# A change to a kernel

A Trainium2 kernel in raw Bass. Each change is traced through the code before it is run; then its result is given, and at the end why.

## The inputs

From the reference program:

~~~python
D_MODEL = 1024
BATCH = 1
SEQ = 128
DEPTH = 2
DEC_BATCH = 1
DEC_SEQ = 512
PAST_LEN = 128
GRID_W = 64
HEAD_DIM = 64
N_RET_HEADS = 8
N_NA_HEADS = 8
RET_WIDTH = N_RET_HEADS * HEAD_DIM
NA_WIDTH = N_NA_HEADS * HEAD_DIM
MIX_WIDTH = RET_WIDTH + NA_WIDTH
IN_WIDTH = 4 * RET_WIDTH + 3 * NA_WIDTH
D_FF = 2816
CONV_W = 3
CHUNK = 128
NA_KH_MAX = 8
NA_KW = 16
NA_QB = 16
NA_KB = 2 * NA_KW
ATTN_QBLOCK = 128
ROPE_BASE = 10000.0
EPS = 1e-6
NEG_INF = -1e9
kernel_name = "hymba_retention_natten_prefix_dit"
_drawn_inputs = setup_inputs
def setup_inputs(seed: int = 0) -> dict:
    key = jax.random.key(seed)
    ks = jax.random.split(key, 24)
    f32 = jnp.float32
    def nrm(k, shape, scale):
        return scale * jax.random.normal(k, shape, f32)
    decay_base = jnp.log(jnp.power(2.0, 5.0 + jnp.arange(N_RET_HEADS, dtype=f32)) - 1.0)
    return {
        'x_prompt': nrm(ks[0], (BATCH, SEQ, D_MODEL), 1.0),
        'x_sample': nrm(ks[1], (DEC_BATCH, DEC_SEQ, D_MODEL), 1.0),
        'c': nrm(ks[2], (DEC_BATCH, D_MODEL), 1.0),
        'cache_na_k': nrm(ks[3], (DEC_BATCH, DEPTH, PAST_LEN, N_NA_HEADS, HEAD_DIM), 1.0),
        'cache_na_v': nrm(ks[4], (DEC_BATCH, DEPTH, PAST_LEN, N_NA_HEADS, HEAD_DIM), 1.0),
        'state_ret_fwd': nrm(ks[5], (DEC_BATCH, DEPTH, N_RET_HEADS, HEAD_DIM, HEAD_DIM), 0.5),
        'state_ret_bwd': nrm(ks[6], (DEC_BATCH, DEPTH, N_RET_HEADS, HEAD_DIM, HEAD_DIM), 0.5),
        'c_ctx': nrm(ks[7], (D_MODEL,), 1.0),
        'ada_w': nrm(ks[8], (DEPTH, D_MODEL, 6 * D_MODEL), 0.5 * D_MODEL ** -0.5),
        'ada_b': nrm(ks[9], (DEPTH, 6 * D_MODEL), 0.02),
        'g_pre_mix': 1.0 + nrm(ks[10], (DEPTH, D_MODEL), 0.05),
        'g_post_mix': 1.0 + nrm(ks[11], (DEPTH, D_MODEL), 0.05),
        'g_pre_ffn': 1.0 + nrm(ks[12], (DEPTH, D_MODEL), 0.05),
        'g_post_ffn': 1.0 + nrm(ks[13], (DEPTH, D_MODEL), 0.05),
        'w_in': nrm(ks[14], (DEPTH, D_MODEL, IN_WIDTH), D_MODEL ** -0.5),
        'ret_decay_fwd': decay_base + nrm(ks[15], (DEPTH, N_RET_HEADS), 0.1),
        'ret_decay_bwd': decay_base + nrm(ks[16], (DEPTH, N_RET_HEADS), 0.1),
        'na_rpb': nrm(ks[17], (DEPTH, N_NA_HEADS, 2 * NA_KH_MAX - 1, 2 * NA_KW - 1), 0.5),
        'w_out': nrm(ks[18], (DEPTH, MIX_WIDTH, D_MODEL), MIX_WIDTH ** -0.5),
        'w_up': nrm(ks[19], (DEPTH, D_MODEL, 2 * D_FF), D_MODEL ** -0.5),
        'conv_w': nrm(ks[20], (DEPTH, CONV_W, 2 * D_FF), CONV_W ** -0.5),
        'conv_b': nrm(ks[21], (DEPTH, 2 * D_FF), 0.02),
        'w_down': nrm(ks[22], (DEPTH, D_FF, D_MODEL), D_FF ** -0.5),
    }
def setup_inputs(seed=0):
    import zlib
    import numpy as np
    out = dict(_drawn_inputs(seed))
    spreads = {}
    factors = {'state_ret_fwd': 8.0, 'state_ret_bwd': 8.0, 'conv_b': 5.187}
    for name, (base, spread) in spreads.items():
        noise = np.random.default_rng([zlib.crc32(name.encode()), seed]).standard_normal(out[name].shape)
        drawn = base * np.exp(spread * noise) if base else spread * noise
        out[name] = jnp.asarray(drawn.astype(out[name].dtype))
    for name, factor in factors.items():
        out[name] = (out[name] * factor).astype(out[name].dtype)
    return out
~~~

## The kernel

This version passes the check below. Parts that the changes do not touch are left out, as marked.

~~~python
from contextlib import ExitStack
import numpy as np
import concourse.bass as bass
from concourse import mybir
F32 = mybir.dt.float32
F32R = mybir.dt.float32r
ACT = mybir.ActivationFunctionType
ALU = mybir.AluOpType
AX = mybir.AxisListType
P = 128
D = 1024
DEPTH = 2
# ... lines 13 to 15 left out
NT = TOK // P
# ... lines 17 to 118 left out
def build(nc, t):
    with ExitStack() as ctx:
# ... lines 121 to 230 left out
        bank = [ctx.enter_context(nc.psum_tensor(f"bank{i}", [P, 512], F32)) for i in range(8)]
# ... lines 232 to 303 left out
        mix_hi = counted("mix_hi", NT + GROUPS)
        mix_lo = counted("mix_lo", NT + GROUPS)
        na_s = counted("na_s", 2 * NPU)
        na_m = counted("na_m", 2 * NPU)
        na_e = counted("na_e", 2 * NPU)
        na_t = counted("na_t", 2 * NPU)
        na_p = counted("na_p", NPU)
        na_q = counted("na_q", NPU)
        na_av = counted("na_av", NPU)
        na_r = counted("na_r", GROUPS)
        na_c = counted("na_c", GROUPS)
        na_n = counted("na_n", GROUPS)
        gates_out = counted("gates_out", 16 * 4)
        gates_in = counted("gates_in", 16 * 5)
        y_done = counted("y_done", 4 * (NT - 1))
        y_sq = counted("y_sq", 4 * NT)
        y_copied = counted("y_copied", 2 * NT)
        y_base = counted("y_base", 2)
        post_std = counted("post_std", 2 * NT)
        post_rstd = counted("post_rstd", 2 * NT)
        post_y = counted("post_y", 2 * NT)
        x_half = sem("x_half")
        x_done = counted("x_done", 2 * NT, 2 * NT)
        tap_mid = counted("tap_mid", G_UP)
        tap_left = counted("tap_left", 2 * G_UP)
        conv_done = counted("conv_done", G_UP, 4)
        silu_done = counted("silu_done", KF)
        m_done = counted("m_done", KF, 2)
        mhi_done = counted("mhi_done", KF + KT_KEPT)
        mlo_done = counted("mlo_done", KF + KT_KEPT)
        gap_done = counted("gap_done", 1)
        pad_done = counted("pad_done", 1)
        s_sum_done = counted("s_sum_done", 4)
        s_hi_done = counted("s_hi_done", 4)
        s_lo_done = counted("s_lo_done", 4)
        t1_done = counted("t1_done", NSP)
        t2_done = counted("t2_done", NSP)
        t3_done = counted("t3_done", NSP)
        t4_done = counted("t4_done", NSP)
        blk_hi = counted("blk_hi", PROD * NSP)
        blk_lo = counted("blk_lo", 5 * NSP)
        blk_mm = counted("blk_mm", PROD * NSP)
        u1_done = counted("u1_done", NSP)
        c_sum = counted("c_sum", 5 * NSP)
        u4_done = counted("u4_done", NSP)
        c11_done = counted("c11_done", NSP)
        primed = sem("primed")
        gates = nc.dram_tensor("gates", [DEPTH, 2, 2, D], F32, kind="Internal").ap()
        na_v = nc.dram_tensor("na_v", [DEPTH, TOK, W], F32, kind="Internal").ap()
        block = ctx.enter_context(nc.Block())
        def at(s_, layer, n):
            return layer * PER[s_] + (n + PRIME[s_] + LEAD[s_])
        def full(s, layer):
            return raw_full[s % SLOTS], at(raw_full[s % SLOTS], layer, 16 * (s // SLOTS + 1))
        def freed(s, layer):
            return raw_free[s % SLOTS], at(raw_free[s % SLOTS], layer, s // SLOTS + 1)
        def stream_of(g):
            if g < W_OUT0:
                return stream_in(g // 4, g % 4)
            if g < W_UP0:
                return stream_out(g - W_OUT0)
            return g - W_UP0 + S_UP0 if g < W_DOWN0 else stream_down(g - W_DOWN0)
        halves = [(DH * (h % 2), h // 2) for h in range(H)]
        IN_BANKS = [(0, 4, 1, 5, 2), (3, 6, 0, 4, 1), (5, 2, 3, 6, 0), (5, 4, 6, 7, 0), (5, 4, 6, 7, 0)]
        DOWN_BANKS = IN_BANKS[0]
        def in_bank(b, tt):
            return IN_BANKS[b][tt]
        def qk_bank(b, tt):
            return in_bank(b, 3) if tt % 2 else 7
        qk_blocks = [0, 1]
        MIX_TILES = (1, 2, 3, 4, 0)
        MIX_BANKS = [7, 3, 7, 7, 7]
        KQ_BANKS = [(4, 5), (6, 7), (0, 1), (2, 3), (4, 5), (0, 1), (2, 3), (6, 7)]
        NA_S = [(0, 1), (2, 3)]
        NA_T = (4, 5)
        NA_O = (6, 7)
        RET_BANKS = (1, 2)
        RET_OUT = 3
        INC_BANKS = [1, 2, 3]
        ST_BANK = 3
        out_bank = [[0, 1, 2, 3, 4], [5, 6, 7, 4, 5]]
        FFN_TP = [(0, 1), (2, 3), (6, 7), (6, 7), (4, 5)]
        UP_BANKS = [(0, 4, 1, 5), (2, 6, 3, 7)]
        EARLY = 2
        def nth(i, e):
            return 2 * i + (e - PAIR0)
        def column_banks(i, e, g):
            a_, b_, c_, d_ = UP_BANKS[e]
            if i is None:
                return ((a_, b_), (c_, d_))[g] + (N0,)
            return ((b_, a_), (c_, d_))[g] + (HZ,)
        def pair_of(i, e):
            return e if i is None else 2 * i + e
        def after(i, e):
            return (i, 1) if e == 0 else (i + 1, 0)
        def spare(e):
            return m[:, KF - 1, 0:W] if e else t2_even[:]
        def block_source(n, e):
            a_, g_ = raw[:, 2 * e, :], raw[:, 2 * e + 1, :]
            return (a_[:, 0:W], spare(e), a_[:, 0:W], g_[:, 0:W], a_[:, W:2 * W], spare(e), g_[:, W:2 * W])[n]
        def block_of(w_, n):
            return w_[:, n // 2, n % 2 * W:(n % 2 + 1) * W]
        def pair_full(slot, i, layer):
            return raw_full[slot], at(raw_full[slot], layer, 16 * i + 16 * (S_UP0 // 4 + 1))
        def pair_freed(slot, i, layer):
            return raw_free[slot], at(raw_free[slot], layer, i + (S_UP0 // 4 + 1))
        def h_part(r, k):
            return h_all[:, HP * k:HP * (k + 1), HZ * r:HZ * (r + 1)]
        LEAD_TP = (3, 6)
        LEAD_ADA = 7
        MOD_DVE = [(0, 0), (0, 1), (1, 0), (1, 2), (1, 4)]
        MOD_ACT = [(0, 2), (0, 3), (0, 4), (1, 1), (1, 3)]
        def tp_banks(w, tt):
            return FFN_TP[tt] if w else ((3, 6, 7)[2 * tt % 3], (3, 6, 7)[(2 * tt + 1) % 3])
        @block.sync
        def _(sp_):
            def column(h, i):
                before = LEAD_COLS[0][i]
                if h and before in LEAD_PE:
                    sp_.wait_ge(lead_pe, LEAD_PE.index(before) + 1)
                elif h:
                    sp_.wait_ge(ada_part, LEAD_DVE.index(before) + 1)
                    sp_.wait_ge(lead_dve, LEAD_DVE.index(before) + 1)
                sp_.dma_start(lead[:, i, :], t["lead"][KD * h + i]).then_inc(lead_full[i], 16)
            def weight(g):
                sp_.wait_ge(raw_free[g], 1)
                sp_.dma_start(raw[:, g, :], t["stream"][g, 0:1, :, :].rearrange("o p n -> p (o n)")).then_inc(raw_full[g], 16)
            def tokens(tt):
                src = t["xs"][(tt - 1) * P:tt * P, :] if tt else t["xp"]
                sp_.dma_start(x[:, tt, :], src).then_inc(x_in[tt], 16)
            def stream(layer, first, last):
                with sp_.Fori(first, last) as r:
                    rnd = sp_.snap(r + layer * ROUNDS) if layer else r
                    for s in range(SLOTS):
                        src = t["stream"][s, bass.ds(rnd, 1), :, :].rearrange("o p n -> p (o n)")
                        sp_.wait_ge(raw_free[s], rnd + 1)
                        sp_.dma_start(raw[:, s, :], src).then_inc(raw_full[s], 16)
            sp_.dma_start(cond_row[0:P:32, :], t["cond"].rearrange("o (r n) -> (o r) n", r=4)).then_inc(cond_in, 16)
            sp_.dma_start(cond_T[:], t["cond_T"]).then_inc(cond_T_in, 16)
            for i in range(4):
                column(0, i)
            tokens(0)
            sp_.dma_start(ident[:], t["ident"]).then_inc(ident_in, 16)
            for i in range(4, KD):
                column(0, i)
            sp_.wait_ge(primed, 1)
            tokens(1)
            weight(0)
            sp_.dma_start(par[:], t["par"]).then_inc(gains_in, 16)
            weight(1)
            tokens(2)
            column(1, 0)
            column(1, 1)
            tokens(3)
            column(1, 2)
            column(1, 3)
            tokens(4)
            for i in range(4, KD):
                column(1, i)
            weight(2)
            weight(3)
            for dst, src in [(rope[:], t["rope"]), (dist[:], t["dist"]), (qpos[:], t["qpos"]),
                             (kpos[:], t["kpos"]), (masks[:], t["masks"])]:
                sp_.dma_start(dst, src).then_inc(const_in, 16)
            for layer in range(DEPTH):
                lay = slice(layer, layer + 1)
                for dst, src in [(dec[:, 0, :], t["dec_f"][lay].to_broadcast([P, H])),
# ... lines 471 to 587 left out
        def half_done(w, n, tt, layer):
            if tt < NT - 1:
                return y_done, at(y_done, layer, (NT - 1) * (2 * w + n) + tt + 1)
            last = W_DOWN0 + G_HALF * (n + 1) if w else W_OUT0 + 4 * (n + 1)
            return w_used, at(w_used, layer, last)
# ... lines 593 to 622 left out
        def _(act):
# ... lines 624 to 737 left out
            def tile_squares(w, n, tt, layer):
                b = DOWN_BANKS[tt] if w else out_bank[n][tt]
                i = 2 * NT * w + NT * n + tt
                act.wait_ge(*half_done(w, n, tt, layer))
                act.activation((sq_ffn if w else sq)[:, 0:W], bank[b][:], ACT.Square,
                               accum_out=ssq[:, n, tt:tt + 1]).then_inc(y_sq, 1)
                act.wait_ge(y_sq, at(y_sq, layer, i + 1))
# ... lines 745 to 904 left out
            for layer in range(DEPTH):
# ... lines 906 to 1089 left out
                with act.Fori(1, EARLY) as i:
# ... lines 1091 to 1098 left out
                with act.Fori(EARLY, NSP // 2) as i:
# ... lines 1100 to 1154 left out
        def _(dve):
# ... lines 1156 to 1328 left out
                weigh_scores(1, layer)
            def retention(layer):
                ada(ADA_FIRST + 12, layer)
                ada(ADA_FIRST + 13, layer)
                for c in range(3):
                    split_lo(20 + c, layer)
                    centre(c, layer)
                    weigh_scores(c + 2, layer)
                    if c < 2:
                        decay_queries(c + 2, layer)
                    if c:
                        ada(ADA_FIRST + 13 + c, layer)
                ada(ADA_FIRST + 16, layer)
                split_lo(23, layer)
                ada(ADA_FIRST + 17, layer)
                centre(3, layer)
                for col in range(ADA_FIRST + 18, ADA_FIRST + 21):
                    ada(col, layer)
                centre(NC, layer)
                group_sums(layer)
                split_lo(24, layer)
            def centre(i, layer):
                tt = (i + 1) % NT
                dve.wait_ge(*((ret_t, at(ret_t, layer, i + 1)) if i < NC else (ret_o, at(ret_o, layer, NT))))
                o = bank[RET_OUT][:].rearrange("p (h d) -> p h d", h=H)
                dve.tensor_reduce(gn[:, 0, tt, :], o, AX.X, ALU.add).then_inc(gn_sum, 1)
                dve.wait_ge(gn_sum, at(gn_sum, layer, 2 * i + 1))
                dve.tensor_scalar(gn[:, 1, tt, :], gn[:, 0, tt, :], -1.0 / DH, None, ALU.mult).then_inc(gn_sum, 1)
                dve.wait_ge(gn_sum, at(gn_sum, layer, 2 * i + 2))
                dve.tensor_tensor(vt[:, tt], o, gn[:, 1, tt, :].unsqueeze(2).to_broadcast([P, H, DH]),
                                  ALU.add).then_inc(gn_read, 1)
            def mix_low(ns, layer):
                for n in ns:
                    dve.wait_ge(mix_hi, at(mix_hi, layer, n + 1))
                    dst = (slice(None), slice(0, HP), toks(MIX_TILES[n]))
                    dve.tensor_tensor(aT_lo[dst], blk(bank[MIX_BANKS[n]][:]), aT_hi[dst].bitcast(F32),
                                      ALU.subtract).then_inc(mix_lo, 1)
            def na_weigh(i, layer):
                g, jb = PAIRS[i]
                if g < HP and jb == 0:
                    dve.wait_ge(bias_done, at(bias_done, layer, g + 1))
                dve.wait_ge(na_s, at(na_s, layer, 2 * i + 2))
                if i >= 2:
                    dve.wait_ge(na_t, at(na_t, layer, 2 * i - 2))
                for e in range(2):
                    src, n = bank[NA_S[i % 2][e]], width_of(PAIRS[i])
                    if g == HP:
                        dve.tensor_reduce(nmax[:, i % 2, e:e + 1], src[:, 0:P], AX.X, ALU.max,
                                          negate=True).then_inc(na_m, 1)
                    else:
                        c0 = keys_of(jb)[0]
                        dve.tensor_tensor_reduce(sp[:, i % 2, e, 0:n], src[:, 0:n], bias[:, 2 * g + e, c0:c0 + n],
                                                 -1.0, BIG, ALU.add, ALU.min, nmax[:, i % 2, e:e + 1]).then_inc(na_m, 1)
            def copy_transposed(u, layer):
                n = P * len(spans_of(PAIRS[u]))
                dve.wait_ge(na_t, at(na_t, layer, 2 * u + 2))
                if u >= 2:
                    dve.wait_ge(na_av, at(na_av, layer, u - 1))
                dve.tensor_copy(pt[:, u % 2, 1, 0:n], bank[NA_T[1]][:, 0:n]).then_inc(na_q, 1)
            def group_sums(layer):
                for i in range(NT):
                    tt = (i + 1) % NT
                    dve.wait_ge(gn_sq, at(gn_sq, layer, i + 1))
                    dve.tensor_reduce(gn[:, 2, tt, :], tm[:, tt, :].rearrange("p (h d) -> p h d", h=H), AX.X,
                                      ALU.add).then_inc(gn_step, 1)
            def group_norm(layer):
                for i in range(NT):
                    tt = (i + 1) % NT
                    n = NT + 2 * i
                    dve.wait_ge(gn_std, at(gn_std, layer, i + 1))
                    dve.reciprocal(gn[:, 3, tt, :], gn[:, 3, tt, :]).then_inc(gn_step, 1)
                    dve.wait_ge(gn_step, at(gn_step, layer, n + 1))
                    x3 = vt[:, tt]
                    dve.tensor_tensor(x3, x3, gn[:, 3, tt, :].unsqueeze(2).to_broadcast([P, H, DH]),
                                      ALU.mult).then_inc(gn_step, 1)
                    dve.wait_ge(gn_step, at(gn_step, layer, n + 2))
                    dve.tensor_tensor(sg[:, tt, :], vt[:, tt].rearrange("p h d -> p (h d)"), sg[:, tt, :], ALU.mult).then_inc(ret_done, 1)
            def last_tile(tt, layer):
                i = NT + tt
                if tt == 0:
                    dve.wait_ge(gates_in, at(gates_in, layer, 80))
                else:
                    dve.wait_ge(x_done, at(x_done, layer, i))
                dve.wait_ge(y_sq, at(y_sq, layer, 3 * NT + tt + 1))
                dve.tensor_tensor(zt[:], bank[DOWN_BANKS[tt]][:], gb_ffn[:, 0 if tt == 0 else 1, :], ALU.mult).then_inc(post_y, 1)
                dve.wait_ge(post_std, at(post_std, layer, i + 1))
                dve.reciprocal(rstd[:, tt:tt + 1], std[:, tt:tt + 1]).then_inc(post_rstd, 1)
                dve.wait_ge(post_rstd, at(post_rstd, layer, i + 1))
                dve.scalar_tensor_tensor(x[:, tt, 0:W], y_ffn[:, tt, :], rstd[:, tt:tt + 1], x[:, tt, 0:W],
                                         ALU.mult, ALU.add).then_inc(x_half, 1)
                dve.wait_ge(post_y, at(post_y, layer, i + 1))
                dve.scalar_tensor_tensor(x[:, tt, W:D], zt[:], rstd[:, tt:tt + 1], x[:, tt, W:D],
                                         ALU.mult, ALU.add).then_inc(x_done, 1)
            def post_tile(w, tt, layer):
                y = y_ffn if w else y_mix
                if w and tt == 0:
                    dve.wait_ge(gates_in, at(gates_in, layer, 80))
                c, i = (0 if tt == 0 else 1), NT * w + tt
                dve.wait_ge(post_std, at(post_std, layer, i + 1))
                dve.reciprocal(rstd[:, tt:tt + 1], std[:, tt:tt + 1]).then_inc(post_rstd, 1)
                dve.wait_ge(post_rstd, at(post_rstd, layer, i + 1))
                if tt:
                    dve.wait_ge(x_done, at(x_done, layer, i))
                src = bank[DOWN_BANKS[tt] if w else out_bank[1][tt]][:]
                dve.scalar_tensor_tensor(x[:, tt, 0:W], y[:, tt, :], rstd[:, tt:tt + 1], x[:, tt, 0:W],
                                         ALU.mult, ALU.add)
                dve.scalar_tensor_tensor(zt[:], src, rstd[:, tt:tt + 1], gb_ffn[:, c, :] if w else gb_mix[:, c, W:D],
                                         ALU.mult, ALU.mult).then_inc(post_y, 1)
                dve.wait_ge(post_y, at(post_y, layer, i + 1))
                dve.tensor_tensor(x[:, tt, W:D], x[:, tt, W:D], zt[:], ALU.add).then_inc(x_done, 1)
            def turn_ffn(layer):
                def weight(c):
                    split_lo(W_UP0 + c, layer)
                def root(tt):
                    row_scale(1, tt, layer)
                def mod_(tt):
                    modulate(1, tt, layer)
                post_tile(0, 0, layer)
                root(0)
                post_tile(0, 1, layer)
                root(1)
                mod_(0)
                post_tile(0, 2, layer)
                mod_(1)
                root(2)
                low(1, 0, layer)
                low(1, 1, layer)
                mod_(2)
                weight(0)
                low(1, 2, layer)
                weight(1)
                post_tile(0, 3, layer)
                post_tile(0, 4, layer)
                root(3)
                weight(2)
                weight(3)
                root(4)
                mod_(3)
                dve.wait_ge(norm_mod2, at(norm_mod2, layer, NT + 3))
                dve.tensor_tensor(s_sum[:, 0], h_part(0, 0), h_part(0, 1), ALU.add).then_inc(s_sum_done, 1)
                low(1, 3, layer)
                mod_(4)
                dve.wait_ge(norm_mod, at(norm_mod, layer, 2 * NT))
                dve.wait_ge(s_sum_done, at(s_sum_done, layer, 1))
                dve.tensor_tensor(s_sum[:, 1], s_sum[:, 0], h_part(1, 0), ALU.subtract).then_inc(s_sum_done, 1)
                low(1, 4, layer)
            def turn_mix(layer):
                def root(tt):
                    row_scale(0, tt, layer + 1)
                def mod_(tt):
                    modulate(0, tt, layer + 1)
                def lo(tt):
                    low(0, tt, layer + 1)
                def weight(q):
                    split_lo(q, layer + 1)
                mod_pre(layer + 1)
                weight(0)
                weight(1)
                post_tile(1, 0, layer)
                post_tile(1, 1, layer)
                root(0)
                post_tile(1, 2, layer)
                root(1)
                mod_(0)
                lo(0)
                weight(2)
                weight(3)
# ... lines 1496 to 1509 left out
            def first_half(w, layer):
                y, gb = (y_ffn, gb_ffn) if w else (y_mix, gb_mix)
                dve.wait_ge(gates_in, at(gates_in, layer, 48 if w else 16))
                for tt in range(NT):
                    dve.wait_ge(y_sq, at(y_sq, layer, 2 * NT * w + tt + 1))
                    dve.tensor_tensor(y[:, tt, :], bank[DOWN_BANKS[tt] if w else tt][:], gb[:, 1 if tt else 0, 0:W], ALU.mult).then_inc(y_copied, 1)
                dve.wait_ge(y_sq, at(y_sq, layer, 2 * NT * w + NT))
# ... lines 1517 to 1606 left out
            for layer in range(DEPTH):
# ... lines 1608 to 1776 left out
                with dve.Fori(1, EARLY) as i:
# ... lines 1778 to 1793 left out
                with dve.Fori(EARLY, NSP // 2) as i:
# ... lines 1795 to 1857 left out
        def _(pe):
# ... lines 1859 to 1862 left out
            def norm_transposes(w, tt, layer):
                i = NT * w + tt
                pe.wait_ge(norm_x, at(norm_x, layer, i + 1))
                for half, b in enumerate(tp_banks(w, tt)):
# ... lines 1867 to 1870 left out
                    elif tt < 2:
                        pe.wait_ge(y_copied, at(y_copied, layer, 2 * tt + half + 1))
                        pe.wait_ge(y_sq, at(y_sq, layer, 2 * tt + half + 1))
# ... lines 1874 to 2168 left out
            def second_half(tt, qs, layer):
                tok = toks(tt)
                if tt == 3 and qs[0] == 0:
                    pe.wait_ge(y_copied, at(y_copied, layer, NT))
                    pe.wait_ge(y_sq, at(y_sq, layer, NT))
# ... lines 2174 to 2237 left out
            for layer in range(DEPTH):
# ... lines 2239 to 2366 left out
                for n in range(2):
# ... lines 2368 to 2388 left out
                    for i in range(G_HALF - by_tile):
                        down_ready(i)
                        for tt in range(NT):
                            if i == 0 and n == 0:
                                pe.wait_ge(conv_done, at(conv_done, layer, G_UP - 3 + DOWN_BANKS[tt] % 4))
                            if i == 0:
                                pe.wait_ge(y_copied, at(y_copied, layer, NT * n + (tt + 1)))
                                pe.wait_ge(y_sq, at(y_sq, layer, NT * n + (NT + tt + 1)))
# ... lines 2397 to 2505 left out
~~~

## The check

Each version is built for the chip and then run in the instruction-level simulator with its race detector on. The run must end, and the outputs must be finite and agree with the reference within bounds. A version can fail by a data race, a semaphore race, a deadlock, NaN or inf, wrong values, a read of memory that it has not written, or a refusal by the build. The simulator fills memory that was never written with NaN and refuses most reads of bytes that still belong to an earlier tile.

## Change 1, to the kernel above

~~~diff
--- before.py
+++ after.py
@@ -1409,7 +1409,7 @@
                     dve.wait_ge(gates_in, at(gates_in, layer, 80))
                 else:
                     dve.wait_ge(x_done, at(x_done, layer, i))
-                dve.wait_ge(y_sq, at(y_sq, layer, 3 * NT + tt + 1))
+                dve.wait_ge(*half_done(1, 1, tt, layer))
                 dve.tensor_tensor(zt[:], bank[DOWN_BANKS[tt]][:], gb_ffn[:, 0 if tt == 0 else 1, :], ALU.mult).then_inc(post_y, 1)
                 dve.wait_ge(post_std, at(post_std, layer, i + 1))
                 dve.reciprocal(rstd[:, tt:tt + 1], std[:, tt:tt + 1]).then_inc(post_rstd, 1)
~~~

### Trace

1. The diff has one hunk, in `last_tile(tt, layer)` on the vector queue. The wait `y_sq >= at(y_sq, layer, 3 * NT + tt + 1)` becomes `dve.wait_ge(*half_done(1, 1, tt, layer))`. It guards the read of `bank[DOWN_BANKS[tt]]` into `zt`. Semaphores touched: `y_sq` loses a waiter, and `y_done` or `w_used` gains one. No shape, buffer or index changes.

2. Values of the new wait. `half_done(w, n, tt, layer)` with w=1, n=1 gives, for tt < NT-1 = 4, `y_done, at(y_done, layer, 4 * 3 + tt + 1)`, so 13, 14, 15, 16 within the layer. `y_done` is declared with `4 * (NT - 1)` = 16 counts, so 16 is the last. For tt = 4 it gives `w_used, at(w_used, layer, W_DOWN0 + 2 * G_HALF)`, the last down weight. The name `half_done` is defined at the level of `build`, between the engine blocks, so the vector closure sees it.

3. Who already waits on these values? The scalar engine, in `tile_squares(w, n, tt, layer)`: `act.wait_ge(*half_done(w, n, tt, layer))`, then `act.activation(..., bank[b][:], ACT.Square, accum_out=...)` with `.then_inc(y_sq, 1)`. Here `b = DOWN_BANKS[tt]` for w=1, the same bank. With n=1 its index is i = 2*5 + 5 + tt = 15 + tt, so the increment brings `y_sq` to 16 + tt. The old wait was 3*5 + tt + 1 = 16 + tt. It therefore held the vector read until the scalar square of that very bank had completed.

4. Is the data itself ready under the new wait? `half_done` marks the end of the matmuls of that half and tile, and the scalar queue relies on it before reading. The matmul write is ordered before the vector read. No read of unfinished PSUM arises.

5. Does the new wait leave the scalar read and the vector read of one bank unordered? Take tt = 0: bank `DOWN_BANKS[0]` = `IN_BANKS[0][0]` = 0. When `y_done` reaches 13, the scalar Square reading bank 0 [128, 512] and the vector `tensor_tensor` reading bank 0 over all partitions are both released. The other vector waits ahead are `gates_in >= 80` for tt=0 and `x_done >= i` for later tiles, with i = NT + tt.

6. Do those order the square? `gates_in` is gate traffic, without a visible link to the square of tile 0 of the second half. `x_done` at 5 + tt counts the previous tile's final vector write; that depended on `post_std` at i, the previous tile's std. This reaches the square of tile tt-1, not of tile tt. The `post_std >= i + 1` wait, which needs tile tt's square through `ssq`, now stands after the `zt` multiplication, so it cannot order it.

7. Is an ordering needed between two reads? The Trainium skill's PSUM page says two different engines on one bank and quadrant at once raise a collision, ScalarE read with VectorE read included, with mostly wrong data for the readers. So both being reads does not close the question. The check counts a bank conflict among data races.

8. Does passing code elsewhere separate such reads? `first_half` waits `y_sq >= 2*NT*w + tt + 1` before its multiplication out of the bank, that is, after the square. `post_tile` waits `post_std` before reading `out_bank[1][tt]`, which follows the squares. The PE side waits on `y_copied` and `y_sq` before overwriting. The old line in `last_tile` was of this form; the new one is the only printed place that reads beside the square.

9. Other effects. Later reuse of the bank by the tensor engine must follow both readers. The vector read is counted by `post_y` and the scalar read by `y_sq`; neither increment changed. WAR on `zt`: the prior tile's final `scalar_tensor_tensor` read `zt` and increments `x_done`, which tile tt waits for; at tt=0, the printed lines leave the earlier `zt` readers covered as before, by in-layer waits not touched.

10. Deadlock: `y_done` at 13..16 and `w_used` are raised by the tensor engine, which the scalar queue also needs. The new wait is met no later than the old one, so no cycle is added. Semaphore race: the in-layer increments of both counts come in order from the tensor engine alone, and `wait_ge` gains a reader only.

11. Weighing: values would be right if the reads did not meet, since both read finished sums. The fault is the pair of cross-engine reads of `bank[DOWN_BANKS[tt]]`, both released by the same `half_done` value, with nothing ordering them. It occurs for tiles at both layers wherever `last_tile` runs. The forecast is a PSUM bank conflict reported as a data race.

Verdict before the run: it fails with a data race (chance of passing: 10 in 100).

### Result

The version failed with a data race.

~~~text
PsumBankConflict: PSUM bank conflict (core 0): Activation READ(bank0) and the earlier DVE READ(bank0) both use PSUM bank 0, partitions 0-31, and nothing orders them: the earlier instruction is DVE instruction #2276 and engine Activation is only synchronized with DVE instructions through #2275.
Prior Instruction I-6401 : DVE TensorTensor wait:S[y_done]>=29 out=[dt.float32@zt_set:[[512, 128], [1, 512]]] in=[dt.float32@bank0_set:[[512, 128], [1, 512]], dt.float32@gb_ffn_set:[[1024, 128], [1, 512]]] op=AluOpType.mult  update:S[post_y]++1
Current Instruction I-3154 : ACT Activation wait:S[y_done]>=29 out=[dt.float32@sq_ffn_set:[[512, 128], [1, 512]], dt.float32@ssq_set+5:[[10, 128], [1, 1]]] in=[dt.float32@bank0_set:[[512, 128], [1, 512]], 0, 1, 0] func=ActivationFunctionType.Square  update:S[y_sq]++1
~~~

## Trying a fix

Step 5 found this fault. I-6401 is the DVE product and I-3154 the ACT Square; both wait y_done>=29 (16 + 13), layer 1, tile 0, bank 0. Keeping the early product means the square must wait for its post_y count, only in the last layer.

~~~diff
--- before.py
+++ after.py
@@ -740,4 +740,6 @@
                 i = 2 * NT * w + NT * n + tt
                 act.wait_ge(*half_done(w, n, tt, layer))
+                if w and n and layer == DEPTH - 1:
+                    act.wait_ge(post_y, at(post_y, layer, NT + tt + 1))
                 act.activation((sq_ffn if w else sq)[:, 0:W], bank[b][:], ACT.Square,
                                accum_out=ssq[:, n, tt:tt + 1]).then_inc(y_sq, 1)
~~~

The square of each tile now follows the product that reads its bank, at post_y counts 6 to 10 of the last layer. The new risk is a deadlock: product tt waits for x_done of tile tt-1, which needs post_std of tile tt-1. The scalar queue must therefore take each tile's root before the next square, likely in the left-out lines. A last-layer tile handled by post_tile would also deadlock. Chance of passing: 72 in 100.

The patched version passed the check.

The run confirms that the product-first order, counted by `post_y`, clears the conflict and that the feared deadlock does not occur; the patched version was not run on a chip. The forecast's scalar order rests on left-out lines, as does the guard's assumption that `last_tile` serves every last-layer tile. The patch cures the fault and keeps the change. It gives up the square's release by `half_done` alone: in the last layer the square also waits for what holds the product.

## Why change 1 failed

The rule that decides the case is on the Trainium skill's PSUM page: two engines on one bank and quadrant at once collide, reads against reads included. Before the change the `y_sq` wait protected these lines, since only the scalar Square of the same bank brought that count to 16 + tt. On a chip the harm comes when the two reads overlap: the page reports `PSUM_COLLISION`, status 1004, and mostly wrong data for colliding readers.

The trace in hindsight. The forecast was right, by the real cause. Steps 3 and 5 decided it: index 15 + tt makes `y_sq` 16 + tt, and bank 0 is shared. Step 11 is false in "at both layers wherever": the message is of the second layer, and `turn_mix`, which prepares `layer + 1` and so fits only the first of two layers, takes tiles of that layer through `post_tile(1, tt, layer)`, which reads the bank after `post_std`. That is also why the patched version needs its guard: in the first layer `post_tile` raises `post_y` only after the square, so a square waiting for that count would never start. The result settles the doubt of step 6: nothing orders the pair at tile 0.

To carry over. When a wait on one engine's completed PSUM read is replaced by a wait on the producing matmul, check whether another engine reads the same bank and quadrant on that same signal; two reads collide too. To keep the earlier release, make the other reader wait for this one, and check that no path leads back.
